# A change to a kernel

A Trainium2 kernel in raw Bass for eight cores. Each change is traced through the code before it is run; then its result is given, and at the end why.

## The inputs

From the reference program:

~~~python
D_MODEL = 2048
BATCH = 8
SEQ = 2048
DEPTH = 2
N_META = 16
MLSTM_W = D_MODEL // 2
CONV_W = D_MODEL - MLSTM_W
MLSTM_HEADS = 4
DV = MLSTM_W // MLSTM_HEADS
DQK = DV // 2
QK_W = MLSTM_HEADS * DQK
CHUNK = 64
CONV_K = 3
D_FF = -(-8 * D_MODEL // (3 * 256)) * 256
GATE_CAP = 15.0
EPS = 1e-6
SPLIT_SIZES = (QK_W, QK_W, MLSTM_W, MLSTM_W, MLSTM_HEADS, MLSTM_HEADS, CONV_W, CONV_W, CONV_W)
D_IN = sum(SPLIT_SIZES)
kernel_name = "hymba_mlstm_shortconv_swiglu"
def setup_inputs(seed: int = 0) -> dict:
    key = jax.random.key(seed)
    ks = jax.random.split(key, 14)
    nrm = lambda k, shape, s: jax.random.normal(k, shape, jnp.float32) * s
    gain = lambda k, shape: 1.0 + 0.02 * jax.random.normal(k, shape, jnp.float32)
    b_i = nrm(ks[4], (DEPTH, MLSTM_HEADS), 0.1)
    b_f = 3.0 + nrm(ks[5], (DEPTH, MLSTM_HEADS), 0.5)
    return {
        "x": nrm(ks[0], (BATCH, SEQ, D_MODEL), 1.0),
        "meta_tokens": nrm(ks[1], (N_META, D_MODEL), 1.0),
        "norm_mix_w": gain(ks[2], (DEPTH, D_MODEL)),
        "w_in": nrm(ks[3], (DEPTH, D_MODEL, D_IN), D_MODEL ** -0.5),
        "b_gates": jnp.concatenate([b_i, b_f], axis=-1),
        "conv_w": nrm(ks[6], (DEPTH, CONV_K, CONV_W), CONV_K ** -0.5),
        "mlstm_norm_w": gain(ks[7], (DEPTH, MLSTM_W)),
        "w_out": nrm(ks[8], (DEPTH, D_MODEL, D_MODEL), D_MODEL ** -0.5),
        "norm_ffn_w": gain(ks[9], (DEPTH, D_MODEL)),
        "w_gate": nrm(ks[10], (DEPTH, D_MODEL, D_FF), D_MODEL ** -0.5),
        "w_up": nrm(ks[11], (DEPTH, D_MODEL, D_FF), D_MODEL ** -0.5),
        "w_down": nrm(ks[12], (DEPTH, D_FF, D_MODEL), D_FF ** -0.5),
        "norm_final_w": gain(ks[13], (D_MODEL,)),
    }
~~~

## The kernel

This version passes the check below.

~~~python
from contextlib import ExitStack
import numpy as np
import concourse.bass as bass
import concourse.mybir as mybir
from concourse.bass_utils import run_bass_kernel_spmd
F32 = mybir.dt.float32
BF16 = mybir.dt.bfloat16
AF = mybir.ActivationFunctionType
ALU = mybir.AluOpType
D = 2048
KC = 16
NH = 4
DQK = 128
DV = 256
DFF = 5632
NX = 1024
NM = 16
T = NX + NM
EPS = 1e-6
GATE_CAP = 15.0
ENGS = ("sync", "scalar", "vector", "gpsimd", "tensor")
C_NMW, C_NFW, C_NFIN, C_MNW, C_CVW, C_BG, NCOLS = 0, 32, 64, 80, 96, 144, 160
FF_BLOCKS = [(0, 15), (15, 15), (30, 14)]
GROUPS = [[(0, 348), (348, 346), (694, 346)], [(0, 512), (512, 512)]]
X_GROUPS = [(NM, 512), (NM + 512, 512)]
SEGS = [0, NM, 348, 512, 528, 694, T]
CHUNKS = [[(0, NM)] + [(NM + 128 * i, 128) for i in range(8)], [(128 * i, 128) for i in range(8)]]
NSLOT = 4
PLANS = [
    [("v", 0), ("qk", 0), ("v", 1), ("qk", 1), ("og", 0), ("conv", 0), ("og", 1), ("qk", 2), ("v", 2), ("og", 2),
     ("conv", 1), ("qk", 3), ("v", 3), ("og", 3), ("conv", 2), ("conv", 3)],
    [("v", 0), ("qk", 0), ("og", 0), ("v", 1), ("qk", 1), ("conv", 0), ("og", 1), ("qk", 2), ("v", 2), ("og", 2),
     ("qk", 3), ("v", 3), ("og", 3), ("conv", 1), ("conv", 2), ("conv", 3)],
]
SLOT_COLS = 256
V0_COLS = SLOT_COLS + 8
class Buf:
    __slots__ = ("name", "w", "rs", "excl")
    def __init__(self, name, excl=False):
        self.name = name
        self.w = None
        self.rs = []
        self.excl = excl
class Op:
    __slots__ = ("eng", "fn", "deps", "dma_key", "signal", "count", "group")
    def __init__(self, eng, fn, dma_key, group):
        self.eng = eng
        self.fn = fn
        self.deps = []
        self.dma_key = dma_key
        self.signal = dma_key is not None
        self.count = None
        self.group = group
class Prog:
    def __init__(self):
        self.ops = {e: [] for e in ENGS}
    def op(self, eng, fn, reads=(), writes=(), dma_key=None, group=None):
        o = Op(eng, fn, dma_key, group)
        deps = {}
        def add(p):
            if p is None:
                return
            if p.eng == "tensor" and eng == "tensor":
                return
            if group is not None and p.group == group:
                return
            deps[id(p)] = p
        for r in reads:
            add(r.w)
            if r.excl:
                for rd in r.rs:
                    if rd.eng != eng:
                        add(rd)
        for w in writes:
            add(w.w)
            for rd in w.rs:
                add(rd)
        for w in writes:
            w.w = o
            w.rs = []
        for r in reads:
            if dma_key is None:
                r.rs = [rd for rd in r.rs if rd.eng != eng or rd.dma_key is not None]
            r.rs.append(o)
        deps.pop(id(o), None)
        o.deps = list(deps.values())
        for p in o.deps:
            p.signal = True
        self.ops[eng].append(o)
        return o
    def dma_keys(self):
        ks = set()
        for e in ENGS:
            for o in self.ops[e]:
                if o.dma_key is not None:
                    ks.add(o.dma_key)
        return sorted(ks)
    def emit(self, sems):
        cnt = {}
        for e in ENGS:
            for o in self.ops[e]:
                if not o.signal:
                    continue
                key = ("dma", o.dma_key) if o.dma_key is not None else ("eng", e)
                cnt[key] = cnt.get(key, 0) + (16 if o.dma_key is not None else 1)
                o.count = (key, cnt[key])
        def run(e):
            def body(engobj):
                seen = {}
                for o in self.ops[e]:
                    need = {}
                    for p in o.deps:
                        k, v = p.count
                        if seen.get(k, 0) >= v:
                            continue
                        if need.get(k, 0) < v:
                            need[k] = v
                    for k, v in need.items():
                        engobj.wait_ge(sems[k], v)
                        seen[k] = v
                    ins = o.fn(engobj)
                    if o.signal:
                        k, v = o.count
                        ins.then_inc(sems[k], 16 if k[0] == "dma" else 1)
            return body
        return {e: run(e) for e in ENGS}
def heads_layout():
    q0, k0, v0, o0, g0, u0, b0, c0 = 0, 512, 1024, 2048, 3072, 3080, 4104, 5128
    def cols_of(base, i, w):
        return np.arange(base + i * w, base + (i + 1) * w)
    def qk(h):
        return np.concatenate([cols_of(q0, h, 128), cols_of(k0, h, 128)])
    def v(h):
        return cols_of(v0, h, 256)
    def og(h):
        return cols_of(o0, h, 256)
    def conv(p):
        a, b = 2 * p, 2 * p + 1
        return [np.concatenate([cols_of(u0, a, 128), cols_of(c0, a, 128)]),
                np.concatenate([cols_of(b0, a, 128), cols_of(u0, b, 128)]),
                np.concatenate([cols_of(c0, b, 128), cols_of(b0, b, 128)])]
    at = {"qk": qk, "v": v, "og": og}
    v0g = np.concatenate([v(0), np.arange(g0, g0 + 8)])
    rest = []
    for kind, i in PLANS[0]:
        if (kind, i) != ("v", 0):
            rest += conv(i) if kind == "conv" else [at[kind](i)]
    return v0g, rest
def build_nc():
    nc = bass.Bass("TRN2", target_bir_lowering=False)
    def din(name, shape):
        return nc.dram_tensor(name, shape, F32, kind="ExternalInput").ap()
    x_d = din("x", [2 * NX, D])
    meta_d = din("meta", [NM, D])
    w_v0_d = din("w_v0", [2, 128, KC * V0_COLS])
    w_in_d = din("w_in", [2, 23, 128, KC * SLOT_COLS])
    w_out_d = din("w_out", [2, 8, 128, KC * SLOT_COLS])
    w_gu_d = din("w_gu", [2, 44, 128, KC * SLOT_COLS])
    w_dn_d = [din(f"w_dn{i}", [2, 8, 128, nb * SLOT_COLS]) for i, (tb, nb) in enumerate(FF_BLOCKS)]
    cols_d = din("cols", [128, NCOLS])
    cst_d = din("cst", [128, 512])
    out_d = nc.dram_tensor("out", [2 * NX, D], F32, kind="ExternalOutput").ap()
    cst_s = [nc.dram_tensor(f"cst_keep{l}", [128, NH * (DV + 1)], F32, kind="Internal").ap() for l in range(2)]
    P = Prog()
    es = ExitStack()
    with es:
        sb = lambda name, shape, dt: es.enter_context(nc.sbuf_tensor(name, shape, dt))
        hT = sb("hT", [128, KC, T], F32)
        hb = sb("hb", [128, KC, T], BF16)
        mx = sb("mx", [128, KC, T], BF16)
        wb = [sb(f"wb{i}", [128, KC * (V0_COLS if i == 0 else SLOT_COLS)], BF16) for i in range(NSLOT)]
        QK_N = 2 * 2 * T
        VT_N = 2 * 9 * (DV + 2)
        qv = sb("qv", [128, QK_N + VT_N], BF16)
        SW = 516
        scr = sb("scr", [128, 3, SW], F32)
        rrow = sb("rrow", [128, T], F32)
        acc = sb("acc", [128, T], F32)
        rcol = sb("rcol", [128, 9], F32)
        ssq = sb("ssq", [128, 9], F32)
        cst = sb("cst_sb", [128, 384], F32)
        cols = sb("cols_sb", [128, NCOLS], F32)
        ident_bf = sb("ident_bf", [128, 128], BF16)
        U_bf = sb("U_bf", [128, 128], BF16)
        eps_col = sb("eps_col", [128, 1], F32)
        one_col = sb("one_col", [128, 1], F32)
        graw = sb("graw", [128, 9, 8], F32)
        gth = sb("gth", [128, 9, 8], F32)
        gli = sb("gli", [128, 9, 4], F32)
        glf = sb("glf", [128, 9, 4], F32)
        gcol = sb("gcol", [128, 9, 4], F32)
        bcol = sb("bcol", [128, 9, 4], F32)
        gres = sb("gres", [128, 9, 4], F32)
        glf3 = sb("glf3", [128, 3, 9, 4], BF16)
        cstate = sb("cstate", [128, NH, DV + 1], F32)
        cbf = sb("cbf", [128, DV + 2], BF16)
        ctail = sb("ctail", [128, 16, 2], F32)
        ebc = sb("ebc", [128, 128], F32)
        tmpm = sb("tmpm", [128, 128], F32)
        atm = sb("atm", [128, 128], F32)
        swt = sb("swt", [128, 128], BF16)
        qtil = sb("qtil", [128, 128], BF16)
        ktil = sb("ktil", [128, 128], BF16)
        hmn = sb("hmn", [128, DV], BF16)
        ep = sb("ep", [128, 8], F32)
        banks = [es.enter_context(nc.psum_tensor(f"bank{i}", [128, 512], F32)) for i in range(8)]
        ident_f = cst[:, 0:128]
        maskneg = cst[:, 128:256]
        ones_f = cst[:, 256:384]
        def grid(name, n, m):
            return [[Buf(f"{name}{i}_{j}") for j in range(m)] for i in range(n)]
        b_hT, b_hb, b_mx = grid("hT", KC, 6), grid("hb", KC, 6), grid("mx", KC, 6)
        b_wb = [Buf(f"wb{i}") for i in range(NSLOT)]
        b_qk, b_vt = [Buf("qk0"), Buf("qk1")], [Buf("vt0"), Buf("vt1")]
        b_scr = [Buf(f"scr{i}") for i in range(3)]
        b_r = [Buf(f"r{g}") for g in range(6)]
        b_acc = [Buf(f"acc{g}") for g in range(6)]
        b_rcol = [Buf(f"rcol{c}") for c in range(9)]
        b_bank = [Buf(f"bank{i}", excl=True) for i in range(8)]
        b_cst, b_cols, b_idb, b_ub, b_eps = Buf("cst"), Buf("cols"), Buf("idb"), Buf("ub"), Buf("eps")
        b_graw, b_gth, b_gli, b_glf, b_gcol, b_bcol, b_gres, b_glf3 = (
            Buf(n) for n in ("graw", "gth", "gli", "glf", "gcol", "bcol", "gres", "glf3"))
        b_cstate = [Buf(f"cst{i}") for i in range(NH)]
        b_keep = [Buf("keep0"), Buf("keep1")]
        b_cbf, b_ctail = Buf("cbf"), [Buf(f"ctail{i}") for i in range(16)]
        b_ebc, b_tmpm, b_atm, b_swt, b_qtil, b_ktil, b_hmn, b_ep = (
            Buf(n) for n in ("ebc", "tmpm", "atm", "swt", "qtil", "ktil", "hmn", "ep"))
        def mm(out, lhsT, rhs, start, stop, reads, writes):
            P.op("tensor", lambda e: e.matmul(out, lhsT=lhsT, rhs=rhs, start=start, stop=stop), reads, writes)
        def tr(out, in_, ident, reads, writes):
            P.op("tensor", lambda e: e.transpose(out, in_, ident), reads, writes)
        def act(out, in_, func, reads, writes, bias=None, scale=None, accum_out=None):
            kw = {}
            if bias is not None:
                kw["bias"] = bias
            if scale is not None:
                kw["scale"] = scale
            if accum_out is not None:
                kw["accum_out"] = accum_out
            P.op("scalar", lambda e: e.activation(out, in_, func, **kw), reads, writes)
        def tt(out, in0, in1, op, reads, writes):
            P.op("vector", lambda e: e.tensor_tensor(out, in0, in1, op), reads, writes)
        def stt(out, in0, scalar, in1, op0, op1, reads, writes):
            P.op("vector", lambda e: e.scalar_tensor_tensor(out, in0, scalar, in1, op0, op1), reads, writes)
        def ts(out, in0, s1, s2, op0, op1, reads, writes):
            if s2 is None:
                P.op("vector", lambda e: e.tensor_scalar(out, in0, s1, None, op0), reads, writes)
            else:
                P.op("vector", lambda e: e.tensor_scalar(out, in0, s1, s2, op0, op1), reads, writes)
        def cp(out, in_, reads, writes, eng="vector"):
            if eng == "scalar":
                act(out, in_, AF.Copy, reads, writes)
            else:
                P.op("vector", lambda e: e.tensor_copy(out, in_), reads, writes)
        def memset(ap, val, writes):
            P.op("vector", lambda e: e.memset(ap, val), (), writes)
        def dma(eng, out, in_, reads, writes, key):
            P.op(eng, lambda e: e.dma_start(out=out, in_=in_), reads, writes, dma_key=key)
        stream = []
        for hf in range(2):
            for l in range(2):
                place, n = {}, 0
                for what in PLANS[0][1:]:
                    place[what] = n
                    n += 3 if what[0] == "conv" else 1
                stream.append((w_v0_d[l], KC * V0_COLS))
                for what in PLANS[l][1:]:
                    for i in range(3 if what[0] == "conv" else 1):
                        stream.append((w_in_d[l, place[what] + i], KC * SLOT_COLS))
                stream += [(w_out_d[l, i], KC * SLOT_COLS) for i in range(8)]
                for bi, (tb, nb) in enumerate(FF_BLOCKS):
                    stream += [(w_gu_d[l, tb + j], KC * SLOT_COLS) for j in range(nb)]
                    stream += [(w_dn_d[bi][l, i], nb * SLOT_COLS) for i in range(8)]
        wst = {"use": 0, "load": 0}
        def wfetch():
            i = wst["load"]
            if i < len(stream):
                s = i % NSLOT
                src, n = stream[i]
                dma("gpsimd", wb[s][:, 0:n], src, (), [b_wb[s]], f"wb{s}")
                wst["load"] = i + 1
        def wuse(width=SLOT_COLS):
            s = wst["use"] % NSLOT
            wst["use"] += 1
            return (lambda k, off, n: wb[s][:, k * width + off:k * width + off + n]), b_wb[s]
        ring = {"i": 0, "set": [0, 1, 2, 3, 4]}
        def next_bank():
            st = ring["set"]
            b = st[ring["i"] % len(st)]
            ring["i"] += 1
            return b
        pend = {"later": [], "steps": None, "credit": 0.0, "rate": 0.0}
        def after(n, fn):
            pend["later"].append([n, fn])
        def run_later(every=False):
            due = []
            for item in pend["later"]:
                item[0] -= 1
                if item[0] <= 0 or every:
                    due.append(item)
            pend["later"] = [i for i in pend["later"] if i not in due]
            for item in due:
                item[1]()
        at = {"og": -1, "qk": -1, "v": -1, "A": -1, "B": -1, "s": 0}
        def step_ready():
            nch, s = len(cur["chunks"]), at["s"]
            if pend["steps"] is None:
                return False
            t0, n = cur["chunks"][(s - 2) % nch]
            ok_c = s < 2 or at["og"] >= len(cur["groups"]) * ((s - 2) // nch) + over(t0, n)[-1]
            ok_b = not 1 <= s <= NH * nch or at["v"] >= (s - 1) // nch
            ok_a = s >= NH * nch or at["qk"] >= s // nch
            return ok_a and ok_b and ok_c
        def run_step():
            if next(pend["steps"], None) is None:
                pend["steps"] = None
            at["s"] += 1
        def steps_until(what, h):
            while at[what] < h:
                assert step_ready()
                run_step()
                pend["credit"] -= 1.0
        def tick(weight=1.0):
            run_later()
            if pend["steps"] is not None:
                pend["credit"] = min(pend["credit"] + pend["rate"] * weight, 3.0)
                while pend["credit"] >= 1.0 and step_ready():
                    pend["credit"] -= 1.0
                    run_step()
        cur = {"hf": 0, "groups": GROUPS[0], "chunks": CHUNKS[0]}
        def segs(t0, n):
            return [i for i in range(len(SEGS) - 1) if t0 < SEGS[i + 1] and SEGS[i] < t0 + n]
        def on(bufs, g):
            return [bufs[i] for i in segs(*cur["groups"][g])]
        def over(t0, n):
            return [g for g, (a, m) in enumerate(cur["groups"]) if t0 < a + m and a < t0 + n]
        def unit(wap, bw, off, src, bsrc, order, g):
            t0, tn = cur["groups"][g]
            b = next_bank()
            for i, k in enumerate(order):
                mm(banks[b][:, 0:tn], wap(k, off, 128), src[:, k, t0:t0 + tn], i == 0, i == len(order) - 1,
                   [bw] + on(bsrc[k], g), [b_bank[b]])
            return b
        ALLK = list(range(KC))
        def norm_row(g):
            t0, tn = cur["groups"][g]
            b = next_bank()
            mm(banks[b][:, 0:tn], ones_f, acc[:, t0:t0 + tn], True, True, [b_cst] + on(b_acc, g), [b_bank[b]])
            act(rrow[:, t0:t0 + tn], banks[b][:, 0:tn], AF.Ln, [b_bank[b], b_eps], on(b_r, g), bias=eps_col[:, 0:1], scale=1.0 / D)
            act(rrow[:, t0:t0 + tn], rrow[:, t0:t0 + tn], AF.Exp, on(b_r, g), on(b_r, g), scale=-0.5)
        def norm_col(g):
            cs = [c for c, (t0, n) in enumerate(cur["chunks"]) if over(t0, n) and over(t0, n)[-1] == g]
            b = next_bank()
            for c in cs:
                t0, n = cur["chunks"][c]
                mm(banks[b][0:n, c:c + 1], acc[:, t0:t0 + n], ones_f[:, 0:1], True, True,
                   [b_cst] + [b_acc[i] for i in segs(t0, n)], [b_bank[b]])
            parts = [[c] for c in cs if cur["chunks"][c][1] < 128] + [[c for c in cs if cur["chunks"][c][1] == 128]]
            for p in parts:
                if not p:
                    continue
                n = cur["chunks"][p[0]][1]
                o, bf = rcol[0:n, p[0]:p[-1] + 1], [b_rcol[c] for c in p]
                act(o, banks[b][0:n, p[0]:p[-1] + 1], AF.Ln, [b_bank[b], b_eps], bf, bias=eps_col[0:n, 0:1], scale=1.0 / D)
                act(o, o, AF.Exp, bf, bf, scale=-0.5)
        def residual(f, g, b, wcol, final):
            t0, tn = cur["groups"][g]
            h = hT[:, f, t0:t0 + tn]
            tt(h, banks[b][:, 0:tn], h, ALU.add, [b_bank[b]], on(b_hT[f], g))
            if wcol is None:
                return
            a = acc[:, t0:t0 + tn]
            if f == 0:
                act(a, h, AF.Square, on(b_hT[f], g), on(b_acc, g))
            else:
                si = (f * len(cur["groups"]) + g) % 3
                sq = scr[:, si, 0:tn]
                act(sq, h, AF.Square, on(b_hT[f], g), [b_scr[si]])
                tt(a, a, sq, ALU.add, [b_scr[si]], on(b_acc, g))
            w = cols[:, wcol + f:wcol + f + 1]
            if final:
                act(h, h, AF.Copy, [b_cols], on(b_hT[f], g), scale=w)
            else:
                act(hb[:, f, t0:t0 + tn], h, AF.Copy, [b_cols] + on(b_hT[f], g), on(b_hb[f], g), scale=w)
        def stage(j):
            return mx[:, 4 * j:4 * j + 4, :].rearrange("p a b -> p (a b)").bitcast(F32), [b for k in range(4 * j, 4 * j + 4) for b in b_mx[k]]
        def qv_stage(j):
            return qv[:, 4096 * j:4096 * (j + 1)].bitcast(F32), b_qk + b_vt
        def fetch_x(hf, c, st, bst, key):
            t0, n = CHUNKS[hf][c]
            if hf == 0 and c == 0:
                src = meta_d[:, :]
            else:
                r0 = hf * NX + 128 * (c - (1 if hf == 0 else 0))
                src = x_d[r0:r0 + 128, :]
            dma("sync", st[0:n, 0:D], src, (), bst, key)
        def load_tile(c, st, bst, wcol):
            t0, n = cur["chunks"][c]
            gs = segs(t0, n)
            junk = scr[:, :, :].rearrange("p a b -> p (a b)").bitcast(BF16)
            act(junk[0:n, 0:D], st[0:n, 0:D], AF.Square, bst, b_scr + [b_rcol[c]], accum_out=ssq[0:n, c:c + 1])
            o = rcol[0:n, c:c + 1]
            act(o, ssq[0:n, c:c + 1], AF.Ln, [b_rcol[c], b_eps], [b_rcol[c]], bias=eps_col[0:n, 0:1], scale=1.0 / D)
            act(o, o, AF.Exp, [b_rcol[c]], [b_rcol[c]], scale=-0.5)
            for kq in range(4):
                b = next_bank()
                for j in range(4):
                    k = 4 * kq + j
                    tr(banks[b][:, n * j:n * j + n], st[0:n, 128 * k:128 * k + 128], ident_f[0:n, 0:n],
                       bst + [b_cst], [b_bank[b]])
                pv = banks[b][:, 0:4 * n].rearrange("p (a b) -> p a b", a=4)
                ks = range(4 * kq, 4 * kq + 4)
                cp(hT[:, 4 * kq:4 * kq + 4, t0:t0 + n], pv, [b_bank[b]], [b_hT[k][g] for k in ks for g in gs],
                   eng="scalar" if kq % 2 else "vector")
                wv = cols[:, wcol + 4 * kq:wcol + 4 * kq + 4].unsqueeze(2).broadcast_to([128, 4, n])
                tt(hb[:, 4 * kq:4 * kq + 4, t0:t0 + n], pv, wv, ALU.mult, [b_bank[b], b_cols],
                   [b_hb[k][g] for k in ks for g in gs])
            if c > 0:
                row_of(c - 1)
        def row_of(c):
            t0, n = cur["chunks"][c]
            gs = segs(t0, n)
            b = next_bank()
            tr(banks[b][:, 0:n], rcol[0:n, c:c + 1].broadcast_to([n, 128]), ident_f[0:n, 0:n], [b_rcol[c], b_cst], [b_bank[b]])
            cp(rrow[:, t0:t0 + n], banks[b][:, 0:n], [b_bank[b]], [b_r[g] for g in gs])
        def store_tile(hf, groups, i, st, bst, key):
            c = i + (1 if hf == 0 else 0)
            t0, n = CHUNKS[hf][c]
            gs = segs(t0, n)
            for kq in range(4):
                b = next_bank()
                for j in range(4):
                    k = 4 * kq + j
                    tr(banks[b][:, 128 * j:128 * j + 128], hT[:, k, t0:t0 + 128], ident_f,
                       [b_hT[k][g] for g in gs] + [b_cst], [b_bank[b]])
                o = st[:, 512 * kq:512 * kq + 512]
                if kq % 2:
                    act(o, banks[b][:, :], AF.Copy, [b_bank[b], b_rcol[c]], bst, scale=rcol[:, c:c + 1])
                else:
                    ts(o, banks[b][:, :], rcol[:, c:c + 1], None, ALU.mult, None, [b_bank[b], b_rcol[c]], bst)
            r0 = hf * NX + 128 * i
            dma("sync", out_d[r0:r0 + 128, :], st[:, 0:D], bst, (), key)
        qk_v = qv[:, 0:QK_N].rearrange("p (h s t) -> p h s t", h=2, s=2)
        vt = qv[:, QK_N:QK_N + VT_N].rearrange("p (h c d) -> p h c d", h=2, c=9)
        def v_unit(h, wap, bw, width, c, l):
            par = h % 2
            steps_until("B", h - 2)
            if c == len(cur["chunks"]) - 1:
                at["v"] = h
            t0, n = cur["chunks"][c]
            gs = segs(t0, n)
            b = next_bank()
            for k in range(KC):
                mm(banks[b][0:n, 0:width], hb[:, k, t0:t0 + n], wap(k, 0, width), k == 0, k == KC - 1,
                   [b_hb[k][g] for g in gs] + [bw], [b_bank[b]])
            act(vt[0:n, par, c, 0:DV], banks[b][0:n, 0:DV], AF.Copy, [b_bank[b], b_rcol[c]], [b_vt[par]],
                scale=rcol[0:n, c:c + 1])
            if width > SLOT_COLS:
                stt(graw[0:n, c, :], banks[b][0:n, DV:DV + 8], rcol[0:n, c:c + 1], cols[0:n, C_BG + 8 * l:C_BG + 8 * l + 8],
                    ALU.mult, ALU.add, [b_bank[b], b_rcol[c], b_cols], [b_graw])
            tick(0.75)
        def qk_units(h, wap, bw, g):
            par = h % 2
            steps_until("A", h - 2)
            if g == len(cur["groups"]) - 1:
                at["qk"] = h
            t0, tn = cur["groups"][g]
            b = unit(wap, bw, 0, hb, b_hb, ALLK, g)
            stt(qk_v[:, par, 0, t0:t0 + tn], banks[b][:, 0:tn], DQK ** -0.5, rrow[:, t0:t0 + tn], ALU.mult, ALU.mult,
                [b_bank[b]] + on(b_r, g), [b_qk[par]])
            tick()
            b = unit(wap, bw, 128, hb, b_hb, ALLK, g)
            tt(qk_v[:, par, 1, t0:t0 + tn], banks[b][:, 0:tn], rrow[:, t0:t0 + tn], ALU.mult, [b_bank[b]] + on(b_r, g), [b_qk[par]])
            tick()
        def og_slot(h):
            wap, bw = wuse()
            for g, (t0, tn) in enumerate(cur["groups"]):
                for j in range(2):
                    b = unit(wap, bw, 128 * j, hb, b_hb, ALLK, g)
                    s = scr[:, 2 - j, 0:tn]
                    tt(s, banks[b][:, 0:tn], rrow[:, t0:t0 + tn], ALU.mult, [b_bank[b]] + on(b_r, g), [b_scr[2 - j]])
                    if j == 1:
                        for jj in range(2):
                            act(mx[:, 2 * h + jj, t0:t0 + tn], scr[:, 2 - jj, 0:tn], AF.Sigmoid, [b_scr[2 - jj]], on(b_mx[2 * h + jj], g))
                        at["og"] = len(cur["groups"]) * h + g
                    tick()
            wfetch()
        def conv_pair(l, hf, p):
            ws = [wuse()]
            for cc in range(2):
                c = 2 * p + cc
                ws.append(wuse())
                at = [(0, 0), (0, 128), (1, 0)] if cc == 0 else [(1, 128), (2, 0), (2, 128)]
                (u_s, u_o), (c_s, c_o), (b_s, b_o) = at
                wc = [cols[:, C_CVW + l * 24 + j * 8 + c:C_CVW + l * 24 + j * 8 + c + 1] for j in range(3)]
                for g, (t0, tn) in enumerate(cur["groups"]):
                    ai = g % 2
                    a, bA = scr[:, ai, :], b_scr[ai]
                    cb, bC = scr[:, 2, 0:tn], b_scr[2]
                    r2, r1 = acc[:, t0:t0 + tn], rrow[:, t0:t0 + tn]
                    b = unit(ws[u_s][0], ws[u_s][1], u_o, hb, b_hb, ALLK, g)
                    if g > 0:
                        pn = cur["groups"][g - 1][1]
                        cp(a[:, 0:2], scr[:, 1 - ai, pn:pn + 2], [b_scr[1 - ai]], [bA])
                    elif hf == 0:
                        memset(a[:, 0:2], 0.0, [bA])
                    else:
                        cp(a[:, 0:2], ctail[:, l * 8 + c, :], [b_ctail[l * 8 + c]], [bA])
                    tt(a[:, 2:2 + tn], banks[b][:, 0:tn], r2, ALU.mult, [b_bank[b]] + on(b_acc, g), [bA])
                    tick()
                    b = unit(ws[c_s][0], ws[c_s][1], c_o, hb, b_hb, ALLK, g)
                    tt(a[:, 2:2 + tn], banks[b][:, 0:tn], a[:, 2:2 + tn], ALU.mult, [b_bank[b]], [bA])
                    tick()
                    b = unit(ws[b_s][0], ws[b_s][1], b_o, hb, b_hb, ALLK, g)
                    ts(cb, a[:, 2:2 + tn], wc[2], None, ALU.mult, None, [bA, b_cols], [bC])
                    stt(cb, a[:, 1:1 + tn], wc[1], cb, ALU.mult, ALU.add, [bA, b_cols], [bC])
                    stt(cb, a[:, 0:tn], wc[0], cb, ALU.mult, ALU.add, [bA, b_cols], [bC])
                    if hf == 0 and g == len(cur["groups"]) - 1:
                        cp(ctail[:, l * 8 + c, :], a[:, tn:tn + 2], [bA], [b_ctail[l * 8 + c]])
                    tt(cb, cb, r1, ALU.mult, on(b_r, g), [bC])
                    tt(mx[:, 8 + c, t0:t0 + tn], banks[b][:, 0:tn], cb, ALU.mult, [b_bank[b], bC], on(b_mx[8 + c], g))
                    tick()
                if cc == 0:
                    wfetch()
            wfetch()
            wfetch()
        def gates_chain():
            act(gth[:, :, :], graw[:, :, :], AF.Tanh, [b_graw], [b_gth], scale=1.0 / GATE_CAP)
            ts(gli[:, :, :], gth[:, :, 0:4], GATE_CAP, None, ALU.mult, None, [b_gth], [b_gli])
            act(glf[:, :, :], gth[:, :, 4:8], AF.Exp, [b_gth], [b_glf], scale=-GATE_CAP)
            act(glf[:, :, :], glf[:, :, :], AF.Ln, [b_glf, b_eps], [b_glf], bias=one_col[:, 0:1])
            ts(glf[:, :, :], glf[:, :, :], -1.0, None, ALU.mult, None, [b_glf], [b_glf])
            ts(glf3[:, 0, :, :], glf[:, :, :], 1.0, None, ALU.mult, None, [b_glf], [b_glf3])
            tt(gres[:, :, :], glf[:, :, :], glf3[:, 0, :, :], ALU.subtract, [b_glf, b_glf3], [b_gres])
            ts(glf3[:, 1, :, :], gres[:, :, :], 1.0, None, ALU.mult, None, [b_gres], [b_glf3])
            tt(gres[:, :, :], gres[:, :, :], glf3[:, 1, :, :], ALU.subtract, [b_glf3], [b_gres])
            ts(glf3[:, 2, :, :], gres[:, :, :], 1.0, None, ALU.mult, None, [b_gres], [b_glf3])
        def gates_sum():
            b = next_bank()
            for c, (t0, n) in enumerate(cur["chunks"]):
                for i3 in range(3):
                    mm(banks[b][0:n, 4 * c:4 * c + 4], U_bf[0:n, 0:n], glf3[0:n, i3, c, :], i3 == 0, i3 == 2,
                       [b_ub, b_glf3], [b_bank[b]])
            nch = len(cur["chunks"])
            c0 = 0
            if cur["chunks"][0][1] < 128:
                n = cur["chunks"][0][1]
                cp(bcol[0:n, 0, :], banks[b][0:n, 0:4], [b_bank[b]], [b_bcol])
                c0 = 1
            cp(bcol[:, c0:nch, :], banks[b][:, 4 * c0:4 * nch].rearrange("p (a b) -> p a b", b=4), [b_bank[b]], [b_bcol])
            tt(gcol[:, 0:nch, :], gli[:, 0:nch, :], bcol[:, 0:nch, :], ALU.subtract, [b_gli, b_bcol], [b_gcol])
        def mlstm_steps(l, hf):
            MBA, MBN, MBC = 5, 6, 7
            bA, bN, bC = b_bank[MBA], b_bank[MBN], b_bank[MBC]
            Bbc_r = banks[MBA][:, 0:128]
            kps_r = banks[MBA][:, 128:192].bitcast(BF16)
            ST_r = banks[MBA][:, 256:384]
            hmT_r = [banks[MBA][:, 384 + 64 * j:448 + 64 * j].bitcast(BF16) for j in range(2)]
            num_r = banks[MBN]
            dC_r = banks[MBC]
            chunks, groups = cur["chunks"], cur["groups"]
            todo = [(h, c) for h in range(NH) for c in range(len(chunks))]
            ns = len(todo)
            if hf > 0:
                cp(cbf[:, 0:DV + 1], cstate[:, 0, :], [b_cstate[0]], [b_cbf], eng="scalar")
            for s in range(ns + 2):
                hasC, hasB, hasA = 0 <= s - 2 < ns, 0 <= s - 1 < ns, s < ns
                if hasB:
                    hB, cB = todo[s - 1]
                    if cB == len(chunks) - 1:
                        at["B"] = hB
                    nB = chunks[cB][1]
                    pB = hB % 2
                    firstB = (hf == 0 and cB == 0)
                    vB = vt[0:nB, pB, cB, 0:DV + 1]
                    if not firstB:
                        mm(num_r[0:nB, 0:DV + 1], qtil[:, 0:nB], cbf[:, 0:DV + 1], True, False, [b_qtil, b_cbf], [bN])
                    mm(num_r[0:nB, 0:DV + 1], swt[0:nB, 0:nB], vB, firstB, True, [b_swt, b_vt[pB]], [bN])
                    mm(dC_r[:, 0:DV + 1], ktil[0:nB, :], vB, True, True, [b_ktil, b_vt[pB]], [bC])
                if hasA:
                    hA, cA = todo[s]
                    if cA == len(chunks) - 1:
                        at["A"] = hA
                    tA, nA = chunks[cA]
                    pA = hA % 2
                    firstA = (hf == 0 and cA == 0)
                    qA, kA = qk_v[:, pA, 0, tA:tA + nA], qk_v[:, pA, 1, tA:tA + nA]
                    tr(Bbc_r[:, 0:nA], bcol[0:nA, cA, hA:hA + 1].broadcast_to([nA, 128]), ident_f[0:nA, 0:nA], [b_bcol, b_cst], [bA])
                    mm(ST_r[0:nA, 0:nA], kA, qA, True, True, [b_qk[pA]], [bA])
                    tr(kps_r[0:nA, :], kA, ident_bf[:, :], [b_qk[pA], b_idb], [bA])
                if hasC:
                    hC, cC = todo[s - 2]
                    tC, nC = chunks[cC]
                    gC = segs(tC, nC)
                    for j in range(2):
                        tr(hmT_r[j][:, 0:nC], hmn[0:nC, 128 * j:128 * j + 128], ident_bf[0:nC, 0:nC], [b_hmn, b_idb], [bA])
                if hasA:
                    stt(tmpm[0:nA, 0:nA], Bbc_r[0:nA, 0:nA], gcol[0:nA, cA, hA:hA + 1], maskneg[0:nA, 0:nA], ALU.add, ALU.add,
                        [bA, b_gcol, b_cst], [b_tmpm])
                if hasB:
                    cst_h = cstate[:, hB, :]
                    if firstB:
                        cp(cst_h, dC_r[:, 0:DV + 1], [bC], [b_cstate[hB]])
                    else:
                        stt(cst_h, cst_h, ebc[:, nB - 1:nB], dC_r[:, 0:DV + 1], ALU.mult, ALU.add, [b_ebc, bC], [b_cstate[hB]])
                if hasA:
                    act(atm[0:nA, 0:nA], tmpm[0:nA, 0:nA], AF.Exp, [b_tmpm], [b_atm])
                    act(ebc[:, 0:nA], Bbc_r[:, 0:nA], AF.Exp, [bA], [b_ebc])
                    tt(swt[0:nA, 0:nA], ST_r[0:nA, 0:nA], atm[0:nA, 0:nA], ALU.mult, [bA, b_atm], [b_swt])
                    ts(ktil[0:nA, :], kps_r[0:nA, :], atm[0:nA, nA - 1:nA], None, ALU.mult, None, [bA, b_atm], [b_ktil])
                if hasB:
                    n = nB
                    act(ep[0:n, 1:2], num_r[0:n, DV:DV + 1], AF.Square, [bN], [b_ep])
                    act(hmn[0:n, :], num_r[0:n, 0:DV], AF.Square, [bN], [b_hmn, b_ep], accum_out=ep[0:n, 0:1])
                    if cB + 1 < len(chunks):
                        cp(cbf[:, 0:DV + 1], cst_h, [b_cstate[hB]], [b_cbf], eng="scalar")
                    elif hf > 0 and hB + 1 < NH:
                        cp(cbf[:, 0:DV + 1], cstate[:, hB + 1, :], [b_cstate[hB + 1]], [b_cbf], eng="scalar")
                if hasC:
                    nw = C_MNW + l * 8 + 2 * hC
                    for j in range(2):
                        o = mx[:, 2 * hC + j, tC:tC + nC]
                        stt(o, hmT_r[j][:, 0:nC], cols[:, nw + j:nw + j + 1], o, ALU.mult, ALU.mult,
                            [bA, b_cols], [b_mx[2 * hC + j][g] for g in gC])
                if hasB:
                    ts(ep[0:n, 2:3], ep[0:n, 1:2], 1.0, EPS, ALU.max, ALU.mult, [b_ep], [b_ep])
                if hasA and not firstA:
                    tt(qtil[:, 0:nA], qA, ebc[:, 0:nA], ALU.mult, [b_qk[pA], b_ebc], [b_qtil])
                if hasB:
                    act(ep[0:n, 4:5], ep[0:n, 0:1], AF.Ln, [b_ep], [b_ep], scale=1.0 / DV, bias=ep[0:n, 2:3])
                    act(ep[0:n, 5:6], ep[0:n, 4:5], AF.Exp, [b_ep], [b_ep], scale=-0.5)
                    act(hmn[0:n, :], num_r[0:n, 0:DV], AF.Copy, [bN, b_ep], [b_hmn], scale=ep[0:n, 5:6])
                yield s
        def square_rows():
            for g, (t0, tn) in enumerate(cur["groups"]):
                r1 = rrow[:, t0:t0 + tn]
                tt(acc[:, t0:t0 + tn], r1, r1, ALU.mult, on(b_r, g), on(b_acc, g))
        def heads_phase(l, hf, loader):
            chunks, groups = cur["chunks"], cur["groups"]
            at.update({"og": -1, "qk": -1, "v": -1, "A": -1, "B": -1, "s": 0})
            n_units = 20 * 2 * len(groups)
            pend["rate"] = (len(chunks) * NH + 2) / (n_units * 0.93)
            if loader is not None:
                v0, qk0, v1, qk1 = wuse(V0_COLS), wuse(), wuse(), wuse()
                nch = len(chunks)
                lag = 3 if hf == 0 else 2
                done = 0
                for i in range(nch + lag):
                    if i < nch:
                        loader(i)
                        if i == lag - 1:
                            memset(vt[:, :, :, DV:DV + 1], 1.0, b_vt)
                    if i == nch:
                        row_of(nch - 1)
                    c = i - lag
                    if c < 0:
                        continue
                    v_unit(0, v0[0], v0[1], V0_COLS, c, l)
                    v_unit(1, v1[0], v1[1], SLOT_COLS, c, l)
                    if c == nch - 1:
                        wfetch()
                        gates_chain()
                        after(3, gates_sum)
                    while done < len(groups) and sum(groups[done]) <= sum(chunks[c]):
                        qk_units(0, qk0[0], qk0[1], done)
                        if done == len(groups) - 1:
                            wfetch()
                            wfetch()
                        qk_units(1, qk1[0], qk1[1], done)
                        done += 1
                wfetch()
                run_later(True)
                square_rows()
                ring["set"] = [0, 1, 2, 3, 4]
                pend["steps"] = mlstm_steps(l, hf)
            else:
                memset(vt[:, :, :, DV:DV + 1], 1.0, b_vt)
                w = wuse(V0_COLS)
                for c in range(len(chunks)):
                    v_unit(0, w[0], w[1], V0_COLS, c, l)
                wfetch()
                gates_chain()
                after(3, gates_sum)
                w = wuse()
                for g in range(len(groups)):
                    qk_units(0, w[0], w[1], g)
                wfetch()
                run_later(True)
                square_rows()
                pend["steps"] = mlstm_steps(l, hf)
                pend["rate"] *= 40 / 44.0
            def qk_slot(h):
                w = wuse()
                for g in range(len(groups)):
                    qk_units(h, w[0], w[1], g)
                wfetch()
            def v_slot(h):
                w = wuse()
                for c in range(len(chunks)):
                    v_unit(h, w[0], w[1], SLOT_COLS, c, l)
                wfetch()
            do = {"qk": qk_slot, "v": v_slot, "og": og_slot, "conv": lambda i: conv_pair(l, hf, i)}
            for kind, i in PLANS[l][4 if loader is not None else 2:]:
                do[kind](i)
            while pend["steps"] is not None:
                run_step()
            pend["credit"] = 0.0
        MIXK = list(range(8, KC)) + list(range(8))
        def outproj_phase(l):
            ng = len(cur["groups"])
            for s in range(8):
                wap, bw = wuse()
                for ft in range(2):
                    f = 2 * s + ft
                    for g in range(ng):
                        b = unit(wap, bw, 128 * ft, mx, b_mx, MIXK, g)
                        residual(f, g, b, C_NFW + 16 * l, False)
                        if f == KC - 1:
                            after(2, lambda g=g: norm_row(g))
                        tick()
                wfetch()
        def ffn_phase(l, nxt):
            groups = cur["groups"]
            ng = len(groups)
            wcol, final, finish = nxt
            ring["set"] = list(range(8))
            si = 0
            for bi, (tb, nb) in enumerate(FF_BLOCKS):
                for j in range(nb):
                    wap, bw = wuse()
                    for g, (t0, tn) in enumerate(groups):
                        s, bS = scr[:, si, 0:tn], b_scr[si]
                        si = (si + 1) % 3
                        r1 = rrow[:, t0:t0 + tn]
                        b = unit(wap, bw, 0, hb, b_hb, ALLK, g)
                        tick()
                        tt(s, banks[b][:, 0:tn], r1, ALU.mult, [b_bank[b]] + on(b_r, g), [bS])
                        act(s, s, AF.Silu, [bS], [bS])
                        b = unit(wap, bw, 128, hb, b_hb, ALLK, g)
                        tick()
                        tt(s, banks[b][:, 0:tn], s, ALU.mult, [b_bank[b]], [bS])
                        tt(mx[:, j, t0:t0 + tn], s, r1, ALU.mult, [bS] + on(b_r, g), on(b_mx[j], g))
                    wfetch()
                last = bi == len(FF_BLOCKS) - 1
                for sl in range(8):
                    wap, bw = wuse()
                    for ft in range(2):
                        f = 2 * sl + ft
                        for g in range(ng):
                            b = unit(wap, bw, 128 * ft, mx, b_mx, list(range(nb)), g)
                            residual(f, g, b, wcol if last else None, final)
                            if last and f == KC - 1:
                                after(2, lambda g=g: finish(g))
                            tick()
                    wfetch()
        dma("sync", cst[:, :], cst_d[:, 0:384], (), [b_cst], "c_cst")
        dma("sync", cols[:, :], cols_d[:, :], (), [b_cols], "c_cols")
        for c in range(4):
            st, bst = stage(c)
            fetch_x(0, c, st, bst, f"st{c}")
        for i in range(NSLOT):
            wfetch()
        dma("gpsimd", ident_bf[:, :], cst_d[:, 0:128], (), [b_idb], "c_idb")
        dma("gpsimd", U_bf[:, :], cst_d[:, 384:512], (), [b_ub], "c_ub")
        memset(bcol[:, :, :], 0.0, [b_bcol])
        memset(eps_col[:, :], EPS, [b_eps])
        memset(one_col[:, :], 1.0, [b_eps])
        memset(graw[:, :, :], 0.0, [b_graw])
        def both(g):
            norm_row(g)
            norm_col(g)
        for hf in range(2):
            groups0, chunks0 = GROUPS[hf - 1], CHUNKS[hf - 1]
            cur["hf"], cur["groups"], cur["chunks"] = hf, GROUPS[hf], CHUNKS[hf]
            def loader(c, hf=hf):
                if hf == 0:
                    st, bst = stage(c % 4)
                    load_tile(c, st, bst, C_NMW)
                    if c + 4 < len(CHUNKS[0]):
                        fetch_x(0, c + 4, st, bst, f"st{c % 4}")
                    return
                so, bso = stage(2 + c % 2)
                store_tile(0, GROUPS[0], c, so, bso, f"so{c % 2}")
                if c < 2:
                    st, bst = qv_stage(c)
                else:
                    st, bst = stage(c % 2)
                load_tile(c, st, bst, C_NMW)
                if c == 0:
                    for i in (2, 3):
                        st, bst = stage(i % 2)
                        fetch_x(1, i, st, bst, f"st{i % 2}")
                elif c >= 2 and c + 2 < len(CHUNKS[1]):
                    fetch_x(1, c + 2, st, bst, f"st{c % 2}")
            for l in range(2):
                if hf == 1:
                    dma("sync", cstate[:, :, :].rearrange("p a b -> p (a b)"), cst_s[l][:, :], [b_keep[l]], b_cstate, "ckl")
                if l == 0:
                    ring["set"] = list(range(8))
                heads_phase(l, hf, loader if l == 0 else None)
                if hf == 0:
                    dma("sync", cst_s[l][:, :], cstate[:, :, :].rearrange("p a b -> p (a b)"), b_cstate, [b_keep[l]], "cks")
                if hf == 0 and l == 1:
                    for c in range(2):
                        st, bst = qv_stage(c)
                        fetch_x(1, c, st, bst, f"qs{c}")
                if hf == 0 and l == 1:
                    cur["groups"] = X_GROUPS
                outproj_phase(l)
                if l == 0:
                    ffn_phase(l, (C_NMW + 16, False, both))
                else:
                    ffn_phase(l, (C_NFIN, True, norm_col))
                if l == 0:
                    ring["set"] = [0, 1, 2, 3, 4]
            run_later(True)
        for i in range(8):
            so, bso = stage(i % 4)
            store_tile(1, GROUPS[1], i, so, bso, f"se{i % 4}")
        b_fin = [Buf("fin_act"), Buf("fin_dve")]
        act(ep[0:1, 6:7], one_col[0:1, 0:1], AF.Copy, [b_eps], [b_fin[0]])
        memset(ep[0:1, 7:8], 0.0, [b_fin[1]])
        ends = [b for j in range(4) for b in stage(j)[1]]
        P.op("sync", lambda e: None, b_fin + b_wb + b_bank, ends)
        sems = {}
        for e in ENGS:
            sems[("eng", e)] = es.enter_context(nc.semaphore(f"s_{e}"))
        for k in P.dma_keys():
            sems[("dma", k)] = es.enter_context(nc.semaphore(f"d_{k}"))
        bodies = P.emit(sems)
        with nc.Block() as block:
            block.sync(bodies["sync"])
            block.scalar(bodies["scalar"])
            block.vector(bodies["vector"])
            block.gpsimd(bodies["gpsimd"])
            block.tensor(bodies["tensor"])
    return nc
def host_tables(norm_mix_w, norm_ffn_w, norm_final_w, mlstm_norm_w, conv_w, b_gates):
    cols = np.zeros((128, NCOLS), np.float32)
    for l in range(2):
        cols[:, C_NMW + 16 * l:C_NMW + 16 * l + 16] = np.asarray(norm_mix_w[l], np.float32).reshape(16, 128).T
        cols[:, C_NFW + 16 * l:C_NFW + 16 * l + 16] = np.asarray(norm_ffn_w[l], np.float32).reshape(16, 128).T
        cols[:, C_MNW + 8 * l:C_MNW + 8 * l + 8] = np.asarray(mlstm_norm_w[l], np.float32).reshape(8, 128).T
        for j in range(3):
            cols[:, C_CVW + 24 * l + 8 * j:C_CVW + 24 * l + 8 * j + 8] = np.asarray(conv_w[l, j], np.float32).reshape(8, 128).T
        cols[:, C_BG + 8 * l:C_BG + 8 * l + 8] = np.broadcast_to(np.asarray(b_gates[l], np.float32)[None, :], (128, 8))
    cols[:, C_NFIN:C_NFIN + 16] = np.asarray(norm_final_w, np.float32).reshape(16, 128).T
    cst = np.zeros((128, 512), np.float32)
    s = np.arange(128)[:, None]
    t = np.arange(128)[None, :]
    cst[:, 0:128] = np.eye(128, dtype=np.float32)
    cst[:, 128:256] = np.where(s <= t, 0.0, -30000.0).astype(np.float32)
    cst[:, 256:384] = 1.0
    cst[:, 384:512] = (s <= t).astype(np.float32)
    return cols, cst
def slots_of(w, kn):
    n = w.shape[1] // SLOT_COLS
    return np.ascontiguousarray(w.reshape(kn, 128, n, SLOT_COLS).transpose(2, 1, 0, 3).reshape(n, 128, kn * SLOT_COLS))
def weight_layout(w_in, w_out, w_gate, w_up, w_down):
    v0g, rest = heads_layout()
    order = np.concatenate(rest)
    gu = np.stack([np.asarray(w_gate, np.float32).reshape(2, D, 44, 128), np.asarray(w_up, np.float32).reshape(2, D, 44, 128)], axis=3)
    gu = gu.reshape(2, D, 44 * SLOT_COLS)
    w = {
        "w_v0": np.ascontiguousarray(np.stack([w_in[l][:, v0g].reshape(KC, 128, V0_COLS).transpose(1, 0, 2).reshape(128, -1) for l in range(2)])),
        "w_in": np.stack([slots_of(w_in[l][:, order], KC) for l in range(2)]),
        "w_out": np.stack([slots_of(w_out[l], KC) for l in range(2)]),
        "w_gu": np.stack([slots_of(gu[l], KC) for l in range(2)]),
    }
    for i, (tb, nb) in enumerate(FF_BLOCKS):
        w[f"w_dn{i}"] = np.stack([slots_of(w_down[l][128 * tb:128 * (tb + nb)], nb) for l in range(2)])
    return w
_NC_CACHE = {}
def kernel(x, meta_tokens, norm_mix_w, w_in, b_gates, conv_w, mlstm_norm_w, w_out,
           norm_ffn_w, w_gate, w_up, w_down, norm_final_w):
    x = np.asarray(x, np.float32)
    cols, cst = host_tables(np.asarray(norm_mix_w), np.asarray(norm_ffn_w), np.asarray(norm_final_w),
                            np.asarray(mlstm_norm_w), np.asarray(conv_w), np.asarray(b_gates))
    if "nc" not in _NC_CACHE:
        _NC_CACHE["nc"] = build_nc()
    nc = _NC_CACHE["nc"]
    shared = weight_layout(np.asarray(w_in, np.float32), np.asarray(w_out, np.float32), w_gate, w_up,
                           np.asarray(w_down, np.float32))
    shared.update({"meta": np.ascontiguousarray(np.asarray(meta_tokens, np.float32)), "cols": cols, "cst": cst})
    in_maps = [dict(shared, x=np.ascontiguousarray(x[b])) for b in range(8)]
    res = run_bass_kernel_spmd(nc, in_maps, core_ids=list(range(8)))
    return np.stack([np.asarray(r["out"], np.float32) for r in res.results], axis=0)
~~~

## The check

Each version is built for the chip and then run in the instruction-level simulator with its race detector on. The run must end, and the outputs must be finite and agree with the reference within bounds. A version can fail by a data race, a semaphore race, a deadlock, NaN or inf, wrong values, a read of memory that it has not written, or a refusal by the build. The simulator fills memory that was never written with NaN and refuses most reads of bytes that still belong to an earlier tile.

## Change 1, to the kernel above

~~~diff
--- before.py
+++ after.py
@@ -27,7 +27,7 @@
 CHUNKS = [[(0, NM)] + [(NM + 128 * i, 128) for i in range(8)], [(128 * i, 128) for i in range(8)]]
 NSLOT = 4
 PLANS = [
-    [("v", 0), ("qk", 0), ("v", 1), ("qk", 1), ("og", 0), ("conv", 0), ("og", 1), ("qk", 2), ("v", 2), ("og", 2),
+    [("v", 0), ("v", 1), ("qk", 0), ("qk", 1), ("og", 0), ("conv", 0), ("og", 1), ("qk", 2), ("v", 2), ("og", 2),
      ("conv", 1), ("qk", 3), ("v", 3), ("og", 3), ("conv", 2), ("conv", 3)],
     [("v", 0), ("qk", 0), ("og", 0), ("v", 1), ("qk", 1), ("conv", 0), ("og", 1), ("qk", 2), ("v", 2), ("og", 2),
      ("qk", 3), ("v", 3), ("og", 3), ("conv", 1), ("conv", 2), ("conv", 3)],
@@ -386,14 +386,14 @@
             return mx[:, 4 * j:4 * j + 4, :].rearrange("p a b -> p (a b)").bitcast(F32), [b for k in range(4 * j, 4 * j + 4) for b in b_mx[k]]
         def qv_stage(j):
             return qv[:, 4096 * j:4096 * (j + 1)].bitcast(F32), b_qk + b_vt
-        def fetch_x(hf, c, st, bst, key):
+        def fetch_x(hf, c, st, bst, key, eng="sync"):
             t0, n = CHUNKS[hf][c]
             if hf == 0 and c == 0:
                 src = meta_d[:, :]
             else:
                 r0 = hf * NX + 128 * (c - (1 if hf == 0 else 0))
                 src = x_d[r0:r0 + 128, :]
-            dma("sync", st[0:n, 0:D], src, (), bst, key)
+            dma(eng, st[0:n, 0:D], src, (), bst, key)
         def load_tile(c, st, bst, wcol):
             t0, n = cur["chunks"][c]
             gs = segs(t0, n)
@@ -641,30 +641,31 @@
             n_units = 20 * 2 * len(groups)
             pend["rate"] = (len(chunks) * NH + 2) / (n_units * 0.93)
             if loader is not None:
-                v0, qk0, v1, qk1 = wuse(V0_COLS), wuse(), wuse(), wuse()
+                v0, v1, qk0, qk1 = wuse(V0_COLS), wuse(), wuse(), wuse()
                 nch = len(chunks)
-                lag = 3 if hf == 0 else 2
+                lag0, lag = (1, 2) if hf == 0 else (2, 2)
                 done = 0
                 for i in range(nch + lag):
                     if i < nch:
                         loader(i)
-                        if i == lag - 1:
+                        if i == 1:
                             memset(vt[:, :, :, DV:DV + 1], 1.0, b_vt)
                     if i == nch:
                         row_of(nch - 1)
+                    if 0 <= i - lag0 < nch:
+                        v_unit(0, v0[0], v0[1], V0_COLS, i - lag0, l)
                     c = i - lag
                     if c < 0:
                         continue
-                    v_unit(0, v0[0], v0[1], V0_COLS, c, l)
                     v_unit(1, v1[0], v1[1], SLOT_COLS, c, l)
                     if c == nch - 1:
+                        wfetch()
                         wfetch()
                         gates_chain()
                         after(3, gates_sum)
                     while done < len(groups) and sum(groups[done]) <= sum(chunks[c]):
                         qk_units(0, qk0[0], qk0[1], done)
                         if done == len(groups) - 1:
-                            wfetch()
                             wfetch()
                         qk_units(1, qk1[0], qk1[1], done)
                         done += 1
@@ -757,7 +758,7 @@
         dma("sync", cols[:, :], cols_d[:, :], (), [b_cols], "c_cols")
         for c in range(4):
             st, bst = stage(c)
-            fetch_x(0, c, st, bst, f"st{c}")
+            fetch_x(0, c, st, bst, f"si{c}", "sync" if c % 2 == 0 else "scalar")
         for i in range(NSLOT):
             wfetch()
         dma("gpsimd", ident_bf[:, :], cst_d[:, 0:128], (), [b_idb], "c_idb")
~~~

### Trace

1. Hunks in order.
 - `PLANS[0]`: head becomes v0, v1, qk0, qk1. Touches `place`, `stream`, `heads_layout` (host column order) and wb slots 1 and 2.
 - `fetch_x`: gains `eng="sync"` and passes it to `dma`.
 - `heads_phase`, loader branch: `wuse` order; `lag0, lag = (1, 2)` for hf 0 and `(2, 2)` for hf 1; the `vt` memset moves to `i == 1`; `v_unit(0, ...)` runs at `i - lag0`; one `wfetch` moves from the qk0 end to `c == nch - 1`. Touches `hb`, `rcol`, `vt`, `graw`, `rrow`, banks 0-7, wb slots.
 - Prologue: the first four fetches use keys si0..si3, with odd ones on scalar.

2. Host and device order. `heads_layout` builds `rest` from `PLANS[0]` without v0: v1, qk0, qk1, og0, conv0 and so on. `place` walks `PLANS[0][1:]` giving v1=0, qk0=1, qk1=2, og0=3, conv0=4..6. Both loops count conv as three slots, so `w_in_d[l, place]` holds the intended columns. Layer 1 walks `PLANS[1]` but looks places up in the same dictionary. The tail `PLANS[l][4:]` for the loader still begins at og0. Matched.

3. Does the wide tile v0 still land in slot 0, the only one of `V0_COLS` width? Stream per layer: 1 + 23 + 8 + 44 + 24 = 100, a multiple of 4. Layers start at indices 0, 100, 200 and 300, all slot 0. `wuse` hands out v0→0, v1→1, qk0→2, qk1→3, as the stream loads them. Closed by `s = wst["use"] % NSLOT`.

4. Is a weight slot overwritten before its last reader is recorded? With hf 0, nch=9, the last v0 unit is at i = 8+1 = 9 and the last v1 unit at i = 8+2 = 10. Only then does `if c == nch - 1` call two `wfetch`: stream 4→slot 0, 5→slot 1. Both have had their last reads traced, so the writes of `b_wb[0]` and `b_wb[1]` wait on those PE readers. The last group ends at 694+346 = 1040 and chunk 8 ends at 912+128 = 1040, so qk0's last unit also falls at c=8. One `wfetch` follows (6→slot 2), then qk1's units, then the outer `wfetch()` (7→slot 3). Four fetches in total, use=4, load=8, so og0 finds slot 0. With hf 1, the last group ends at 1024 and the last chunk at 1024, with the same order. Had v1 been refilled while later v1 chunks remained, values would be wrong; the placement after `v_unit(1, ...)` excludes it.

5. Does `v_unit(0)` at distance one read written `hb` and `rcol`? Trips, hf 0:
 - i=0: `loader(0)` only; `0 - 1` is negative.
 - i=1: `loader(1)`, memset of `vt`, then `v_unit(0, chunk 0)`; c = -1 continues.
 - i=2: `loader(2)`, v0 of chunk 1, v1 of chunk 0.
 - i=5: `loader(5)`, v0 of chunk 4, v1 of chunk 3, qk of group 0.
 - i=9: `row_of(8)`, v0 of chunk 8, v1 of chunk 7.
 - i=10: `0 <= i - lag0 < nch` is false (9); v1 of chunk 8.
 Every chunk from 0 to 8 is taken once by each head. `load_tile(c)` wrote all 16 k of `hb` and `rcol[c]` in an earlier trip.

6. Segments are coarser than chunks: chunk 1 (16..144) and chunk 2 (144..272) share segment 1. At i=2 `v_unit(0, 1)` reads a Buf whose `w` is chunk 2's `tt`. Is chunk 1's write still ordered before the read? When chunk 2's write was traced, `add(w.w)` made it depend on the previous writer; only tensor-to-tensor pairs are skipped. So the chain of waits covers chunk 1. The Trainium skill's Vector page warns that the engine's DRAIN does not make a same-engine read-after-write safe; the explicit same-engine waits here do not rely on that. In the other direction, loader(3) writing segment 1 waits on the PE readers; this costs time only. Ordered.

7. Do qk units with lag 2 see a complete `rrow`? Group 0 ends at 348; chunk ends are 16, 144, 272, 400, so c=3 triggers at i=5. `row_of(3)` ran inside `load_tile(4)` at i=4. Group 1 ends at 694; chunk 6 ends at 784, i=8; `row_of(6)` ran at i=7. Group 2: c=8, i=10; `row_of(8)` ran at i=9 by `if i == nch`. `hb` for these columns was loaded at i=3, 6 and 8. Complete.

8. The memset of `vt` at i=1. In hf 0 nothing has staged in `qv`; the memset writes only column DV, while `v_unit` writes 0:DV of its rows, so it erases no value. In hf 1, `qv_stage(1)` covers qv 4096..8191, overlapping `vt` from 4160. Its tile is read by `load_tile(1)` in the same trip, before the memset, and both name `b_vt`. The first `v_unit` in hf 1 is at i=2. Had `lag0` been 1 there too, chunk 0's v values would follow tile 1's reads within one trip; the code keeps `(2, 2)` anyway. The hf 1 value of both lags equals the former one, so stores through `rcol` keep their order.

9. Gates. `graw` gets its last chunk at i=9 and `gates_chain` is traced at i=10. `after(3, gates_sum)` counts later ticks: the last group's qk units give four, and `run_later(True)` catches any remainder. `glf3` is written before `gates_sum`. `pend["steps"]` is None throughout the loader, so banks 5-7 in the eight-bank ring meet no mLSTM use. `steps_until("B", -2)` and `("B", -1)` do nothing with `at["B"] = -1`.

10. PSUM banks: the ring sequence changes, yet each `next_bank` user names `b_bank[b]`, created with `excl=True`, so a PE rewrite waits for the vector and scalar readers, and cross-engine readers are serialized. No fixed bank is assumed in the loader.

11. New DMA issue on scalar. Fetches 1 and 3 move fp32 DRAM to an fp32 view of `mx`, with no cast; the Trainium skill's DMA page puts plain loads on SP or ACT and reserves casts for GpSimd. Is any counter shared across queues? `emit` counts a key engine by engine, so a key on both sync and scalar would get counts unrelated to arrival. The keys si0..si3 each have one DMA and are distinct from st0..st3, which remain wholly on sync. `load_tile(1)` waits for si1 ≥ 16 even on scalar itself, since a DMA producer is kept as a dependency. The full 16 is what that page requires for landed data.

12. Reuse of stages: `fetch_x(0, 5, ..., "st1")` on sync writes stage 1, whose last writer is the scalar DMA and whose readers are `load_tile(1)`'s square and transposes. All become waits. st0 serves chunks 4 and 8; the second is issued after the readers of the first, so two st0 DMAs are never in flight together. Later hf 1 uses of st0 and st1 pass through further reads in the same way.

13. Deadlock: every dependency points to an op traced earlier, and every queue runs in trace order, the scalar DMAs at its front included. No cycle can form. Four more semaphores leave the total near thirty-five, under the 256 on the core, of which some are reserved.

14. Weighing: no fault was found. The riskiest new access is `v_unit(0)` reading `hb` one trip behind the loader, closed by the last-writer dependency chained through `add(w.w)`; next is the early refill of wb slot 1, closed by its place after the last `v_unit(1, ...)`. The new queue is closed by the separate si keys. The arithmetic per value is unchanged. The forecast is that the version passes.

Verdict before the run: it passes the check (chance of passing: 93 in 100).

### Result

The version passed the check. It also gave the right result on a Trainium2 chip.

## Why change 1 passed

A near version deadlocked:

~~~text
DeadlockException: Deadlock detected!
simulate(): machine quiescent with 5 timeline(s) still parked — deadlock:
  Core 0: SP waits for an instruction of its own.
  Core 0: SP is stuck at I-54 (EventSemaphore, just before kernel.py:258): d_st1 (Sem120) is 16 and must be >= 80. SP I-57 (DMACopy, kernel.py:258) would add 16, but comes 3 instructions after this wait, on the same engine; 3 more instructions would add to it.
  Core 0: ACT is stuck at I-161 (EventSemaphore, just before kernel.py:240): d_st1 (Sem120) is 16 and must be >= 80. SP I-57 (DMACopy, kernel.py:258) would add 16, but comes 3 instructions after I-54, where SP is stuck; 3 more instructions would add to it.
[cut]
~~~

From that version to this one:

~~~diff
--- before.py
+++ after.py
@@ -759,5 +759,5 @@
         for c in range(4):
             st, bst = stage(c)
-            fetch_x(0, c, st, bst, f"st{c}", "sync" if c % 2 == 0 else "scalar")
+            fetch_x(0, c, st, bst, f"si{c}", "sync" if c % 2 == 0 else "scalar")
         for i in range(NSLOT):
             wfetch()
~~~

The likeliest place to break was the new scalar-issued fetch. `emit` walks `ENGS` with sync first and numbers each key cumulatively, while a wait asks only for that number. This is sound when all increments of a key come from one queue and no two DMAs of the key are in flight together.

In the near version, key `st1` has four sync DMAs: chunk 5 in half 0, then chunks 3, 5 and 7 in half 1. They are numbered 16, 32, 48 and 64. The scalar fetch of chunk 1, which arrives first, is numbered 80. Its completion leaves `d_st1` at 16, as the message says. ACT is parked for 80, likely at the `AF.Square` read in `load_tile(1)`. SP is parked for the same 80 before I-57, likely the chunk 5 fetch into stage 1, because that tile's last writer is the scalar DMA. I-57 and "3 more instructions" are the four missing increments, 4 × 16 = 64, all behind SP's own wait.

The passing line, `fetch_x(0, c, st, bst, f"si{c}", ...)`, gives each first fetch its own key with one DMA, so the wait is for 16. Keys `st0` to `st3` stay on sync alone. The deciding rule comes from `emit`, and the message confirms it.

The shorter v0 lag holds because `load_tile(c)` is traced one trip before `v_unit(0)` of chunk c, and both name `b_hb`, `b_rcol` and the banks.

The trace in hindsight. The forecast was right. Step 11 decided it: a key on both queues "would get counts unrelated to arrival", and the si keys avoid that. Step 13 has a wrong count: "near thirty-five" semaphores; the code makes 5 engine and 26 DMA semaphores, 31 in all. Its argument from trace order is also incomplete alone: the near version meets it and deadlocks, because waits go by counter; step 11 supplies the missing condition. The other recounts hold: 100 stream entries per layer, four refills, group triggers at i = 5, 8 and 10, and vt from 4160. The simulator and chip runs both gave the right result, so no doubt over the shorter lag or the refills stays open for this version.

To carry over. When a DMA is moved to another issuing queue in a program that numbers semaphore counts engine by engine, check that no key is incremented from two queues, and compute the count that the moved DMA's waiters would demand.
